# A change to a kernel

A Trainium2 kernel in Tile. Each change is traced through the code before it is run; then its result is given, and at the end why.

## The inputs

From the reference program:

~~~python
D_MODEL = 1024
BATCH = 1
SEQ = 256
DEPTH = 2
REL_BUCKETS = 32
REL_MAX_EXACT = 16
REL_MAX_DIST = 128
ATTN_HEADS = 8
GLA_HEADS = 4
GLA_DK = 64
GLA_DV = 128
GLA_RANK = 16
GLA_TAU = 16.0
GLA_CHUNK = 64
SWA_HEADS = ATTN_HEADS
SWA_KV_HEADS = 2
SWA_DH = 64
SWA_WINDOW = 128
MOBA_HEADS = ATTN_HEADS
MOBA_KV_HEADS = 2
MOBA_DH = 128
MOBA_BLOCK = 256
MOBA_TOPK = 3
MOBA_Q_CHUNK = 32
EPS = 1e-6
A_WIDTH = GLA_HEADS * GLA_DV
B_WIDTH = SWA_HEADS * SWA_DH
C_WIDTH = MOBA_HEADS * MOBA_DH
EVEN_WIDTH = A_WIDTH + B_WIDTH
EVEN_SPLITS = (GLA_HEADS * GLA_DK, GLA_HEADS * GLA_DK, A_WIDTH, GLA_RANK, A_WIDTH,
               B_WIDTH, SWA_KV_HEADS * SWA_DH, SWA_KV_HEADS * SWA_DH, B_WIDTH)
EVEN_COLS = 2832
ODD_SPLITS = (C_WIDTH, MOBA_KV_HEADS * MOBA_DH, MOBA_KV_HEADS * MOBA_DH, C_WIDTH)
ODD_COLS = 2560
N_EVEN = (DEPTH + 1) // 2
N_ODD = DEPTH // 2
PLE_DIM = 256
N_EVEN_2 = (DEPTH + 1) // 2
N_ODD_2 = DEPTH // 2
DA_HEADS = 4
DA_HEAD_DIM = 64
ROPE_THETA = 500000.0
def setup_inputs(seed=0):
    out = dict(first_inputs(seed))
    for name, value in second_inputs(seed + 1).items():
        if name != "x":
            out[name + "_2"] = value
    for name, value in third_inputs(seed + 2).items():
        if name != "x":
            out[name + "_3"] = value
    return out
def setup_inputs(seed=0):
    import zlib
    import numpy as np
    out = dict(_drawn_inputs(seed))
    spreads = {}
    factors = {'c_ln_b_2': 2.748,
     'attn_norm_g_3': 2.7,
     'mla_q_norm_g_3': 8.0,
     'mla_kv_norm_g_3': 8.0,
     'ffn_norm_g_3': 4.087,
     'final_norm_g_3': 2.979}
    for name, (base, spread) in spreads.items():
        noise = np.random.default_rng([zlib.crc32(name.encode()), seed]).standard_normal(out[name].shape)
        drawn = base * np.exp(spread * noise) if base else spread * noise
        out[name] = jnp.asarray(drawn.astype(out[name].dtype))
    for name, factor in factors.items():
        out[name] = (out[name] * factor).astype(out[name].dtype)
    return out
~~~

## The kernel

This version passes the check below. Parts that the changes do not touch are left out, as marked.

~~~python
import itertools
import math
from contextlib import ExitStack, contextmanager
import numpy as np
import concourse.bass as bass
import concourse.tile as tile
from concourse import mybir
F32 = mybir.dt.float32
F32R = mybir.dt.float32r
I32 = mybir.dt.int32
U32 = mybir.dt.uint32
AF = mybir.ActivationFunctionType
ALU = mybir.AluOpType
AX = mybir.AxisListType
PSUM = bass.MemoryType.PSUM
DRAM = bass.MemoryType.DRAM
P = 128
D = 1024
NEG = -1.0e30
FF = 2816
NE = 8
# ... lines 22 to 38 left out
    def put(name, a):
        o, w = PK_OFF[name]
        assert a.shape[1] == w, name
        pk[:a.shape[0], o:o + w] = a
# ... lines 43 to 66 left out
def expert_tiles(I):
    T = np.empty((NE, FF // P * 3 // 2, P, 2 * D), np.float32)
    for e in range(NE):
        n = 0
        for g0 in range(0, FF // P, 4):
# ... lines 72 to 80 left out
def host_layout(I):
    return {
        "moe": expert_tiles(I),
# ... lines 84 to 90 left out
        "positions_2": np.ascontiguousarray(I["positions_2"].reshape(2, P).T),
    }
def t5_bucket(n):
    n = np.maximum(n, 0)
    nf = np.maximum(n, 1).astype(np.float32)
    large = 16 + (np.log(nf / np.float32(16)) / np.float32(math.log(8.0)) * np.float32(16)).astype(np.int32)
    large = np.minimum(large, 31)
    return np.where(n < 16, n, large)
CONSTS = {
# ... lines 100 to 106 stand in the diff
for _g, _l in CONSTS.items():
    _o = 0
    for _n, _w in _l:
        C_OFF[_n] = (_g, _o, _w)
        _o += _w
    C_W[_g] = _o
def constants():
    f = np.float32
    p = np.arange(P)
    C = {g: np.zeros((P, w), f) for g, w in C_W.items()}
    def put(name, a):
        g, o, w = C_OFF[name]
        C[g][:a.shape[0], o:o + w] = a
    put("ident", np.eye(P, dtype=f))
    j = np.arange(256)
    put("caus", np.where(j[None] <= p[:, None] + 128, 0.0, NEG).astype(f))
    g = np.ones((P, 512), f)
    g[:, ::64] = 0.0
    put("gmask", g)
    s, c = p[:, None], p[None]
    put("bd", ((s <= c) & (s // 64 == c // 64)).astype(f))
    put("ones", np.ones((P, P), f))
# ... lines 129 to 134 stand in the diff
    dist = 255 - np.arange(384)
    put("bk_onehot", (t5_bucket(dist)[None] == np.arange(32)[:, None]).astype(f))
    put("bk_mask", np.broadcast_to(np.where(dist >= 0, 0.0, NEG), (8, 384)).astype(f))
    put("wmask", np.where(j[None] > p[:, None], 0.0, NEG).astype(f))
    kk = np.arange(272)
    put("m3", np.where(kk[None] <= 144 + p[:, None], 0.0, NEG).astype(f))
    pos = np.arange(272, dtype=f)
    inv = {n: np.power(f(10000.0), -np.arange(n, dtype=f) / f(n)).astype(f) for n in (32, 16)}
    d = p % 64
    ang = (pos[None] * inv[32][d % 32][:, None]).astype(f).astype(np.float64)
    put("c64", np.cos(ang).astype(f))
    put("s64", (np.where(d >= 32, -1.0, 1.0)[:, None] * np.sin(ang)).astype(f))
# ... lines 147 to 159 left out
class NextX:
# ... lines 161 to 163 left out
        s.pair = k.x_later(tag, later) if later else k.x_pair(tag, [P, 8, width])
# ... lines 165 to 171 left out
    def half(s, i, squares=True):
# ... lines 173 to 183 left out
    def squares(s, i):
        k, nc, h = s.k, s.k.nc, s.k.h
        cs = slice(512 * i, 512 * i + 512)
# ... lines 187 to 193 left out
    def end(s):
# ... lines 195 to 216 left out
class Last:
# ... lines 218 to 221 left out
    def half(s, t):
        k, nc, h = s.k, s.k.nc, s.k.h
        ssq, ms = k.ts(2), k.ts(1)
        cs = [slice(512 * i, 512 * i + 512) for i in range(2)]
# ... lines 226 to 237 left out
    def end(s):
        pass
class RouterX:
    def __init__(s, k, keep):
        s.k, s.keep = k, keep
# ... lines 243 to 248 left out
    def half(s, i, fill=lambda n: None):
# ... lines 250 to 252 left out
        ps = [k.mm([P, 2, 256]) for _ in range(2)]
# ... lines 254 to 269 left out
    def rows(s, i):
        k, nc, h = s.k, s.k.nc, s.k.h
        cs = slice(512 * i, 512 * i + 512)
# ... lines 273 to 276 left out
    def squares(s, i):
        k, nc, h = s.k, s.k.nc, s.k.h
        cs = slice(512 * i, 512 * i + 512)
# ... lines 280 to 284 left out
        s.ones, s.tris = s.keep([P, 128], F32R), s.keep([P, 128], F32R)
        nc.scalar.copy(s.ones, k.c("ones"))
        nc.gpsimd.tensor_tensor(out=s.tris, in0=k.c("trilT"), in1=k.ident, op=ALU.subtract)
    def rms_ops(s):
        k, nc = s.k, s.k.nc
        s.rR, rr = s.keep([P, 2, 2], F32R), s.keep([P, 2])
        ms = k.ts(2)
# ... lines 292 to 295 left out
        yield from k.rsqrt_ops(rr, ms, 2)
        nc.vector.tensor_copy(s.rR[:, :, 0], rr)
        yield
        nc.vector.tensor_tensor(out=s.rR[:, :, 1], in0=rr, in1=s.rR[:, :, 0].bitcast(F32), op=ALU.subtract)
        s.d = s.keep([P, 2])
        nc.vector.tensor_tensor(out=s.d, in0=s.m8[:, :, 1], in1=s.m8[:, :, 0], op=ALU.subtract)
        yield
# ... lines 303 to 310 stand in the diff
        for _ in range(4):
            between()
        for t in range(2):
            nc.vector.max(s.m8[:, t], s.lg[:, t])
        between()
        for t in range(2):
            nc.vector.max_index(ix[:, t], s.m8[:, t], s.lg[:, t])
        between()
        nc.vector.tensor_copy(ixf, ix)
        between()
        nc.vector.tensor_tensor(out=o12, in0=k.c("iota8")[:, None, None, :].to_broadcast([P, 2, 2, 8]),
                                in1=ixf[:, :, 0:2, None].to_broadcast([P, 2, 2, 8]), op=ALU.is_equal)
        between()
        nc.vector.tensor_tensor(out=s.AmR, in0=s.o1, in1=s.o2, op=ALU.add)
# ... lines 325 to 330 stand in the diff
        nc.tensor.matmul(ps[:, 1], lhsT=s.tris, rhs=s.AmR[:, 1], start=False, stop=True, skip_group_check=True)
# ... lines 332 to 372 stand in the diff
            k.nc.sync.dma_start(raw, src[:, cs])
            return raw, kp, w
        at = k.raws[k.nraw % len(k.raws)]
        if i == 0 and isinstance(at, Halves) and n + 1 not in s.early and n + 1 not in s.where:
            raw = at.both(k.nm("raw"))
# ... lines 378 to 384 stand in the diff
        k.nc.sync.dma_start(raw, src[:, cs])
        return raw, kp, w
    def ahead(s, n, pool=None):
        if n not in s.early:
# ... lines 389 to 396 stand in the diff
        while len(s.ready) < s.k.NH and s.n < len(s.todo):
            s.fetch()
        return s.ready.pop(0)
class OfTwo:
    def __init__(s, tiles, i):
        s.tiles, s.i = tiles, i
    def __getitem__(s, k):
        return s.tiles[k // 4][:, k % 4, s.i]
class InTurn:
    def __init__(s, pools):
        s.pools = list(pools)
    def tile(s, shape, dt, tag, name):
        s.pools.append(s.pools.pop(0))
        return s.pools[-1].tile(shape, dt, tag="one", name=name)
    def keep(s):
        s.pools.pop()
# ... lines 413 to 415 left out
    def tile(s, shape, dt, tag, name):
        if s.n % 2 == 0:
            s.t = s.make(name)
        s.n += 1
        return s.t[:, :D] if s.n % 2 else s.t[:, D:]
# ... lines 421 to 426 left out
class K:
    UE = 1024
    def __init__(s, ctx, tc, A):
        s.tc, s.nc, s.A = tc, tc.nc, A
# ... lines 431 to 435 left out
        s.wr, s.wh, s.wl = s.halves(pool("wr", s.NR // 2)), pool("wh", s.NH), pool("wl", s.NH)
# ... lines 437 to 458 left out
        return Halves(lambda name: pool.tile([P, 2 * D], F32, tag="raw", name=name))
# ... lines 460 to 463 left out
    def phase(s, name, b8=0, b4=0, b2=0, b1=0, raw=0, hl=0, ring=None, ps=(("mm", 4), ("acc", 2), ("fil", 2)), extra=()):
        with ExitStack() as st:
            pool = lambda nm, bufs, **kw: st.enter_context(
                s.tc.tile_pool(name=f"{name}_{nm}", bufs=bufs, reuse_waits="tile", **kw))
# ... lines 468 to 485 left out
    def in_order(s):
        bb = s.nc.cur_bb
        ins = bb.bb.instructions
        last = ins[-1] if len(ins) else None
        yield
        assert s.nc.cur_bb is bb
        at = 0
        if last is not None:
            at = next(k for k in reversed(range(len(ins))) if ins[k] is last) + 1
        if s.chain[0] is not bb:
            s.chain = (bb, {})
        for i in ins[at:]:
            if i.engine in (mybir.EngineType.PE, mybir.EngineType.DVE, mybir.EngineType.Activation):
                prev = s.chain[1].get(i.engine)
                if prev is not None:
                    s.tc.add_manual_dep(i, prev, mybir.DependencyInfo(mybir.DependencyClass.NoSync, mybir.DependencyReason.DATA),
# ... lines 502 to 506 left out
    def c(s, name):
        g, o, w = C_OFF[name]
        return s.ct[g][:, o:o + w]
# ... lines 510 to 517 left out
    def nm(s, b):
        s.n += 1
        return f"{b}{s.n}"
    def t8(s, shape, dt=F32):
        return s.b8.tile(shape, dt, tag="b8", name=s.nm("b8_"))
    def t4(s, shape, dt=F32):
        return s.b4.tile(shape, dt, tag="b4", name=s.nm("b4_"))
    def t2(s, shape, dt=F32):
        if s.b2 is None:
            return s.t4(shape, dt)
        return s.b2.tile(shape, dt, tag="b2", name=s.nm("b2_"))
    def t1(s, shape, dt=F32):
        return s.one.tile(shape, dt, name=s.nm("one_"))
    def t1p(s, shape, dt=F32):
        return s.b1.tile(shape, dt, tag="b1", name=s.nm("b1_"))
    def ts(s, n=8, dt=F32):
        return s.sm.tile([P, n], dt, tag="sm", name=s.nm("sm_"))
    def ps(s, tag, shape=(P, 512)):
        return s.psp[tag].tile(list(shape), F32, tag=tag, name=s.nm(tag))
    def mm(s, shape=(P, 512)):
        return s.ps("mm", shape)
    def acc(s, shape=(P, 512)):
        return s.ps("acc", shape)
    def x_later(s, tag, n):
        ts = [s.xp.tile([P, 8 * 272], F32R, tag=f"{tag}{q}", name=s.nm(f"{tag}{q}_")) for q in "hl"]
        return tuple(t[:, n:n + 2048].rearrange("p (a b) -> p a b", a=8) for t in ts)
    def x_pair(s, tag, shape):
        return tuple(s.xp.tile(shape, F32R, tag=f"{tag}{q}", name=s.nm(f"{tag}{q}_")) for q in "hl")
    def load(s, srcs, kper, n, raw=None):
        m = kper * n
        if raw is None:
            raw = s.raws[s.nraw % len(s.raws)].tile([P, s.UE], F32, tag="raw", name=s.nm("raw"))
            s.nraw += 1
        v, o = raw[:, :m].rearrange("p (k n) -> p k n", k=kper), 0
        for src in srcs if isinstance(srcs, tuple) else (srcs,):
            w = src.shape[1]
# ... lines 554 to 560 stand in the diff
            i = s.nhl % len(s.his)
            s.nhl += 1
            hi = s.his[i].tile([P, s.UE], F32R, tag="hi", name=s.nm("hi"))
            lo = s.los[i].tile([P, s.UE], F32R, tag="lo", name=s.nm("lo"))
        else:
            hi, lo = to
        if pad:
# ... lines 568 to 574 stand in the diff
        return v(hi), v(lo)
    def pieces(s, W, k0, kc, c0, n):
        kper = max(1, min(kc, s.UE // n))
        return [(k, W[(k0 + k) * P:(k0 + min(k + kper, kc)) * P, c0:c0 + n], min(kper, kc - k)) for k in range(0, kc, kper)]
    def units(s, W, k0, kc, c0, n, pre=()):
        for part in s.parts(W, k0, kc, c0, n, pre):
            yield from part
    def parts(s, W, k0, kc, c0, n, pre=()):
        for i, (k, src, kp) in enumerate(s.pieces(W, k0, kc, c0, n)):
            raw = pre[i] if i < len(pre) else s.load(src, kp, n)
            hi, lo = s.split(*raw)
            yield [(k + j, hi[:, j], lo[:, j]) for j in range(kp)]
    def mm3(s, out, lh, ll, rh, rl, start, stop, skip=False):
        nc = s.nc
        nc.tensor.matmul(out, lhsT=lh, rhs=rh, start=start, stop=False, skip_group_check=skip)
        nc.tensor.matmul(out, lhsT=ll, rhs=rh, start=False, stop=False, skip_group_check=skip)
        nc.tensor.matmul(out, lhsT=lh, rhs=rl, start=False, stop=stop, skip_group_check=skip)
# ... lines 592 to 608 left out
        for k, hi, lo in s.units(W, 0, kc, c0, n):
# ... lines 610 to 613 left out
        for _ in s.rsqrt_ops(y, ms, n, rows):
# ... lines 615 to 620 left out
        nc.vector.tensor_scalar(ti, ms.bitcast(I32), 1, None, op0=ALU.logical_shift_right)
# ... lines 622 to 625 left out
        for _ in range(3):
# ... lines 627 to 640 left out
    def split_ps(s, hi, lo, ps, scale):
        nc = s.nc
        if scale is None:
            nc.scalar.copy(hi, ps)
            nc.vector.tensor_tensor(out=lo, in0=ps, in1=hi.bitcast(F32), op=ALU.subtract)
        else:
            nc.scalar.activation(hi, ps, AF.Copy, scale=scale)
            nc.vector.scalar_tensor_tensor(lo, ps, scale, hi.bitcast(F32), op0=ALU.mult, op1=ALU.subtract)
# ... lines 649 to 654 left out
        ps = s.mm([P, 2, P])
# ... lines 656 to 658 left out
            nc.tensor.matmul(ps[:, t], lhsT=s.c("ones"), rhs=dg[:, t], start=(t == 0), stop=True, skip_group_check=True)
# ... lines 660 to 668 left out
        for nb in range(2):
# ... lines 670 to 681 left out
    def probs(s, q, k, add, heads, init, st, ns=(128, 256)):
        nc = s.nc
        mx, neg, sm = st
        E = [s.t2([P, 2, n]) for n in ns]
        c0 = 2 * heads[0]
        ps = [s.mm([P, sum(ns)]) for _ in heads]
# ... lines 688 to 712 left out
    def ahead(s, n, first, second, depth=2):
        got = [first(i) for i in range(min(depth, n))]
# ... lines 715 to 718 left out
    def attend(s, q, k, v, add, init, st, O, meta=None):
        nc = s.nc
        m = 0 if meta is None else 16
        def first(j):
            E = s.probs(q, k, add, (2 * j, 2 * j + 1), init, st, (128 + m, 256 + m))
            if m:
                for t in range(2):
                    nc.gpsimd.tensor_copy(meta[:, t, 2 * j:2 * j + 2], E[t][:, :, :m])
            return E
        def second(j, E):
            PT = [s.probs_T(E[0][:, i, m:], E[1][:, i, m:], i) for i in range(2)]
            for i in range(2):
                h = 2 * j + i
                nc.tensor.matmul(O[0][:, h], lhsT=PT[i][:, 0], rhs=v(h, 0), start=(h == 0), stop=False, skip_group_check=True)
                nc.tensor.matmul(O[1][:, h], lhsT=PT[i][:, 1], rhs=v(h, 0), start=(h == 0), stop=False, skip_group_check=True)
                nc.tensor.matmul(O[1][:, h], lhsT=PT[i][:, 2], rhs=v(h, 1), start=False, stop=False, skip_group_check=True)
# ... lines 735 to 737 left out
    def head_norm(s, ops, gate=None, rg=None):
# ... lines 739 to 770 left out
        ps = s.mm()
# ... lines 772 to 795 left out
    def even(s):
        nc, A = s.nc, s.A
        h = s.h
        W = A["w_in_even"][0]
        X = s.x.pair
        ad = s.mm()
        ag = [s.acc(), s.acc()]
        for k, hi, lo in s.units(W, 0, 8, 1024, 528):
# ... lines 804 to 835 left out
        nc.scalar.activation(az, az, AF.Exp, scale=-1.0)
# ... lines 837 to 846 left out
        nc.scalar.activation(eb, bsf, AF.Exp, scale=1.0 / 16)
        nc.scalar.activation(enb, bsf, AF.Exp, scale=-1.0 / 16)
        dlf = dl.rearrange("p a b -> p (a b)")
        nc.scalar.activation(dlf, dlf, AF.Exp, scale=1.0 / 16)
# ... lines 851 to 903 left out
        ops = []
# ... lines 905 to 928 left out
        half = lambda h_: slice(h_ % 2 * 64, h_ % 2 * 64 + 64)
# ... lines 930 to 937 left out
        _, neg, sm = st
# ... lines 939 to 955 left out
    def odd(s):
        nc, A = s.nc, s.A
        h = s.h
        W = A["w_in_odd"][0]
        X, r = s.x.pair, s.x.r
        kps, vp = s.mm([P, 2, 256]), s.acc([P, 2, 256])
        for k, hi, lo in s.units(W, 0, 8, 1024, 512):
# ... lines 963 to 978 left out
        def first(j):
            return s.probs(lambda h_, t: qT[:, h_, t * P:(t + 1) * P], lambda h_, n: kT[:, h_ // 4, :n],
                           lambda h_, t: s.Bm[:, h_, 128 * (1 - t):], (2 * j, 2 * j + 1), lambda h_, t: -3.0e38, st)
        def second(j, E):
            nc.vector.reciprocal(rs[:, 4 * j:4 * j + 4], st[2][:, 4 * j:4 * j + 4])
            for t in range(2):
                for i in range(2):
                    c = 4 * j + 2 * t + i
                    if t == 0:
                        nc.scalar.activation(E[t][:, i], E[t][:, i], AF.Copy, scale=rs[:, c:c + 1])
                    else:
                        nc.vector.tensor_scalar(E[t][:, i], E[t][:, i], rs[:, c:c + 1], None, op0=ALU.mult)
            PT = [s.probs_T(E[0][:, i], E[1][:, i], i) for i in range(2)]
            o = s.acc([P, 2, 256])
            for i in range(2):
                vv = lambda c: cv[:, c, j // 2 * 128:j // 2 * 128 + 128]
                nc.tensor.matmul(o[:, i], lhsT=vv(0), rhs=PT[i][:, 0:2], start=(i == 0), stop=False, skip_group_check=True)
                nc.tensor.matmul(o[:, i, 128:], lhsT=vv(1), rhs=PT[i][:, 2], start=False, stop=True, skip_group_check=True)
            nc.scalar.activation(oT[:, 2 * j:2 * j + 2], o, AF.Copy, scale=0.5)
# ... lines 998 to 1017 left out
        nblocks = FF // P
        groups = [(0, 2)] + [(g, 4) for g in range(2, nblocks, 4)]
        def second(g0, nblk, hp):
            end = g0 + nblk == nblocks
            us = s.units(w2, g0, nblk, 0, D)
            for group in ([list(us)] if end else [[u] for u in us]):
                for a in range(2):
                    for b in range(2):
                        t, nb = (a, b) if nx.rows else (b, a)
                        cs = slice(nb * 512, (nb + 1) * 512)
                        for k, hi, lo in group:
                            s.mm3(o[t][nb], hp[0][:, k, t * P:(t + 1) * P], hp[1][:, k, t * P:(t + 1) * P],
                                  hi[:, cs], lo[:, cs], g0 + k == 0, g0 + k == nblocks - 1)
                        if end:
                            nc.vector.scalar_tensor_tensor(h[:, t, cs], o[t][nb], x.r[:, t:t + 1], h[:, t, cs], op0=ALU.mult, op1=ALU.add)
                    if end:
                        nx.half(a)
        for g0, nblk in groups:
# ... lines 1036 to 1058 left out
    def ple_pre(s, i, pT, pp, tag, nbs=(0, 1)):
        for nb in nbs:
# ... lines 1061 to 1063 left out
    def halve(s, pp, nb, o, ts=(0, 1)):
        for t in ts:
            s.nc.scalar.activation(pp[:, t, nb * 512:(nb + 1) * 512], o[t], AF.Copy, scale=0.5)
    def ple(s, i, x, pp, nx, pre=((), ()), tags=("acc", "acc")):
        nc, A = s.nc, s.A
# ... lines 1069 to 1071 left out
        for nb in range(2):
# ... lines 1073 to 1088 left out
        ang, k, t, sn, cs = (s.t1([P, 16]) for _ in range(5))
# ... lines 1090 to 1093 left out
        rest = 2 * math.pi
# ... lines 1095 to 1100 left out
        nc.scalar.activation(t, ang, AF.Sin, scale=0.5)
# ... lines 1102 to 1104 left out
    def c0(s):
        nc, A = s.nc, s.A
        h = s.h
        W = A["a_w_in_2"][0]
        s.first_x(s.p("ln_mix0"), "final_gain")
        X, r = s.x.pair, s.x.r
        sn, cs = s.trig()
        lam, la, sub8 = s.ts(2), s.t1([P, 1]), s.t1([P, 1])
        lt = s.t2([P, 64])
        lp = s.p_of_phase("lam")
# ... lines 1115 to 1124 left out
            o = [s.ps(("acc", "fil")[i]) for _ in range(2)]
# ... lines 1126 to 1154 left out
        ops = [s.acc([P, 4, 128]), s.acc([P, 4, 128])]
        st = s.stats(8)
        rs = s.t1([P, 16])
        half = lambda m: slice(m % 2 * 64, m % 2 * 64 + 64)
        def first(hh):
            return s.probs(lambda m, t: qT[half(m), m // 2, t * P:(t + 1) * P], lambda m, n: kT[half(m), m // 2, :n],
                           lambda m, t: s.c("caus")[:, 128 * (1 - t):], (2 * hh, 2 * hh + 1), lambda m, t: -3.0e38, st)
        def second(hh, E):
            r4 = rs[:, 4 * hh:4 * hh + 4]
            nc.vector.reciprocal(r4, st[2][:, 4 * hh:4 * hh + 4])
            nc.vector.tensor_scalar(r4[:, 1:4:2], r4[:, 1:4:2], la, None, op0=ALU.mult)
            for t in range(2):
                e1, e2 = E[t][:, 0], E[t][:, 1]
                nc.scalar.activation(e2, e2, AF.Copy, scale=r4[:, 2 * t + 1:2 * t + 2])
                nc.vector.scalar_tensor_tensor(e1, e1, r4[:, 2 * t:2 * t + 1], e2, op0=ALU.mult, op1=ALU.subtract)
            PT = s.probs_T(E[0][:, 0], E[1][:, 0], hh)
            vv = lambda c: v[:, c, hh * P:(hh + 1) * P]
            nc.tensor.matmul(ops[0][:, hh], lhsT=PT[:, 0], rhs=vv(0), start=(hh == 0), stop=True, skip_group_check=True)
            nc.tensor.matmul(ops[1][:, hh], lhsT=PT[:, 1], rhs=vv(0), start=(hh == 0), stop=False, skip_group_check=True)
            nc.tensor.matmul(ops[1][:, hh], lhsT=PT[:, 2], rhs=vv(1), start=False, stop=True, skip_group_check=True)
# ... lines 1175 to 1200 left out
    def block2a(s):
        with s.tc.tile_pool(name="b2a_pp", bufs=1) as ppp:
            pp = ppp.tile([P, 2, D], F32, name="pp")
# ... lines 1204 to 1212 left out
    def block2b(s):
        with ExitStack() as st:
            pool = lambda nm, bufs, **kw: st.enter_context(s.tc.tile_pool(name="b2b_" + nm, bufs=bufs, **kw))
            ring, kp = s.halves(pool("xr", 5)), pool("pp", 1)
            b4 = [pool(f"b4{i}", 1, reuse_waits="tile") for i in range(4)]
            xw, xt = pool("xw", 1), pool("xt", 1)
            keep = lambda shape, dt=F32: kp.tile(shape, dt, name=s.nm("keep"))
            pq = InTurn([pool("pq", 1, reuse_waits="tile")])
            ps = [pool(f"ps{i}", 1, space=PSUM, reuse_waits="tile") for i in range(8)]
            with s.phase("gm", b8=2, b2=2, ring=(ring, 10), ps=dict(mm=InTurn(ps[:4]), acc=InTurn(ps[4:6]), fil=InTurn(ps[6:]))):
                s.b4 = InTurn(b4)
                s.consts("cm", kp)
                nc = s.nc
                nc.gpsimd.memset(keep([P, 72]), 0.0)
                t = xt.tile([P, 4, 256], F32R, tag="raw", name=s.nm("pT"))
                pT = s.ple_in(1, (t[:, 0:2], t[:, 2:4]))
                units, rest, pp = s.gm(pT, pq, keep, xw.tile([P, 8, 128], F32, tag="raw", name=s.nm("wst")))
# ... lines 1230 to 1236 stand in the diff
                s.b4 = InTurn(b4)
                nx, pre = s.moe(units, ring, rest)
                s.b4 = InTurn(b4)
                s.x3()
                s.b4 = InTurn(b4[1:])
                s.ple(1, nx, pp, s.x, pre, ("acc", "ab"))
    def ple_fill(s, i, pT, tags, out, w0):
        w = [s.split(*s.load(s.A["ple_proj_2"][i][:, nb * 512:(nb + 1) * 512], 2, 512),
                     to=None if nb else [w0[:, q] for q in range(2)]) for nb in range(2)]
        yield
        for nb, (hi, lo) in enumerate(w):
            o = [s.ps(tags[nb]) for _ in range(2)]
            out.append(o)
# ... lines 1250 to 1253 left out
    def gm(s, pT, pq, keep, wst):
        nc, A = s.nc, s.A
        h = s.h
        s.first_x(s.p("ln_mix1"))
        X, r = s.x.pair, s.x.r
        W = A["c_w_in_2"][0]
# ... lines 1260 to 1262 left out
            o = [s.ps(("acc", "fil")[pn % 2]) for _ in range(2)]
# ... lines 1264 to 1272 left out
                nc.gpsimd.tensor_tensor(out=wst, in0=wst, in1=s.c("trilT")[:, None, :].to_broadcast([P, 8, 128]), op=ALU.mult)
# ... lines 1274 to 1301 left out
        units = Units(s)
        for n in range(4, 7):
            units.ahead(n, s.b4)
        sums = []
# ... lines 1306 to 1309 left out
        for nb in range(2):
# ... lines 1311 to 1319 left out
            if nb == 0:
                x.half(0)
# ... lines 1322 to 1324 left out
            with s.in_order():
                units.fetch()
                units.fetch()
                x.half(1, fill)
                x.squares(1)
                x.rows(1)
                x.route(fill)
# ... lines 1332 to 1338 stand in the diff
    def moe(s, units, ring, rest):
        nc, A, tc = s.nc, s.A, s.tc
        x = s.x
        s.experts(units, rest)
        w = A["ple_gate_2"][1]
        raws, s.raws = s.raws, [s.wr]
# ... lines 1345 to 1352 stand in the diff
        nx.half(0)
# ... lines 1354 to 1367 stand in the diff
                cs = slice((j + c) * P, (j + c + 1) * P)
# ... lines 1369 to 1376 stand in the diff
                nc.tensor.transpose(ps[:, t * P:(t + 1) * P], G[:, t, i].bitcast(F32), s.ident)
            for t in range(2):
                nc.tensor.matmul(ps[:, 256:258], lhsT=G[:, t, i], rhs=x.rR[:, t], start=(t == 0), stop=(t == 1), skip_group_check=True)
# ... lines 1380 to 1386 stand in the diff
        after = []
        def piece():
            for a in [a for a in after if a[0] == 0]:
                after.remove(a)
                a[1]()
            for a in after:
# ... lines 1393 to 1407 stand in the diff
            hp = (s.yp if last else s.hp).tile([P, 2, 4, 128], F32R, tag="hp", name=s.nm("hp"))
            g.hp = [hp[:, q] for q in range(2)]
            s.split_ps(g.hp[0][:, :g.n], g.hp[1][:, :g.n], ps[:, :g.n], None)
        def scatter(g, nb, t, Yp):
            cs = slice(nb * 512, (nb + 1) * 512)
# ... lines 1413 to 1419 stand in the diff
                g.y.extend(s.acc() for _ in range(2))
            us = [units.take() for _ in range(2)] if end else None
            for u in range(1 if end else g.n):
# ... lines 1423 to 1432 stand in the diff
                            s.split_ps(Yp[0][:, 0], Yp[0][:, 1], g.y[nb], None)
                        if last:
                            put()
                        else:
                            after.append([4 * nb + 1, put])
                        for t in range(2):
                            after.append([0 if last else 4 * nb + 3 + t, lambda nb=nb, t=t, Yp=Yp: scatter(g, nb, t, Yp[0])])
                if u in hooks:
                    hooks[u]()
                piece()
# ... lines 1443 to 1459 stand in the diff
                            for _ in x.rms:
                                pass
                        units.fetch()
                        todo[1]()
# ... lines 1464 to 1506 stand in the diff
        with s.in_order():
            work(rest)
    def rope_T(s, ps, ct, st, perm, out, scale=1.0):
        nc = s.nc
        m, n = ps.shape[1], ps.shape[2]
        a, b = s.t2([P, m, n]), s.t2([P, m, n])
        bc = lambda x: x[:, None, :].to_broadcast([P, m, n])
        nc.vector.scalar_tensor_tensor(b, ps, scale, bc(st), op0=ALU.mult, op1=ALU.mult)
        nc.vector.scalar_tensor_tensor(a, ps, scale, bc(ct), op0=ALU.mult, op1=ALU.mult)
# ... lines 1516 to 1518 left out
    def rope_tok(s, e, x, c, sn, outs=None):
        rows, g, half = x.shape[0], x.shape[1], x.shape[2] // 2
# ... lines 1521 to 1556 left out
        nc, A = s.nc, s.A
        s.x = s.next_x(s.p("attn_norm"), "final_norm_2", width=272, off=16)
        X = s.x.pair
# ... lines 1560 to 1572 left out
    def mix3(s):
        nc, A = s.nc, s.A
        h = s.h
        s.consts("c3")
        W = A["w_in_3"][0]
# ... lines 1578 to 1585 left out
        X, r = s.x.pair, s.x.r
# ... lines 1587 to 1667 left out
        o = [[s.ps(tg, [P, 384]) for _ in range(2)] for tg in ("acc", "fil")]
# ... lines 1669 to 1685 left out
        (_, hi, lo), = s.units(A["w_ukv_3"][0], 0, 1, 0, 1024)
# ... lines 1687 to 1739 left out
        half = lambda h_: slice(h_ % 2 * 64, h_ % 2 * 64 + 64)
# ... lines 1741 to 1756 left out
    I = {k: np.asarray(v) for k, v in inputs.items()}
# ... lines 1758 to 1763 left out
    arrays, A = {}, {}
# ... lines 1765 to 1767 left out
        A[name] = nc.dram_tensor(f"in_{name}_dram", a.shape, mybir.dt.from_np(a.dtype), kind="ExternalInput").ap()
# ... lines 1769 to 1773 left out
~~~

## The check

Each version is built for the chip and then run in the instruction-level simulator with its race detector on. The run must end, and the outputs must be finite and agree with the reference within bounds. A version can fail by a data race, a semaphore race, a deadlock, NaN or inf, wrong values, a read of memory that it has not written, or a refusal by the build. The simulator fills memory that was never written with NaN and refuses most reads of bytes that still belong to an earlier tile. Tile gives a tile its slot at its first write; tiles of one tag take their slots in the order in which the code first writes them, while other ready work may be reordered; a deadlock over slots is found when the kernel is built. The race detector takes semaphore waits and drains, with what follows from them, as order. Queue order serves between TensorE's matmuls and transposes, except in the row-tile case below; on another engine it does not order a compute instruction's write after an earlier compute instruction's read, whatever the distance. It also counts as data races, when nothing orders them, two engines on one PSUM bank and 32-partition quadrant, reads included; two matmuls from different row tiles of one tiling mode into one bank and quadrant; and two Pool instructions in which different Q7 cores both read or both write the same 16 partitions, the cores being counted from each operand's start partition. A wait on an engine's compute instruction covers its earlier compute instructions. Most reads of SBUF or PSUM bytes last written under another tensor's name are refused, padding included.

## Change 1, to the kernel above

~~~diff
--- before.py
+++ after.py
@@ -100,7 +100,7 @@
     "ck": [("ident", 128), ("caus", 256), ("ones", 128), ("invf", 8)],
     "ce": [("gmask", 512), ("bd", 128), ("swap64", 128)],
     "cr": [("bk_onehot", 384), ("bk_mask", 384), ("wmask", 256)],
-    "cm": [("trilT", 128), ("iota128", 128), ("iota8", 8)],
+    "cm": [("trilT", 128), ("iota128", 128), ("iota8", 8), ("iota64", 128), ("fold", 64), ("rank", 8)],
     "c3": [("m3", 272), ("c64", 272), ("s64", 272), ("swap32", 128), ("tq", 288), ("sel", 128), ("hm", 8)],
 }
 C_OFF, C_W = {}, {}
@@ -129,6 +129,9 @@
     invf = (f(500000.0) ** (-np.arange(0, 16, 2, dtype=f) / f(16))).astype(f)
     put("invf", np.broadcast_to(invf, (P, 8)))
     put("iota128", np.broadcast_to(1 + np.arange(P, dtype=f), (P, P)))
+    put("iota64", np.broadcast_to(1 + np.arange(P, dtype=f) % 64, (P, P)))
+    put("fold", (s % 64 == np.arange(64)[None]).astype(f))
+    put("rank", np.broadcast_to(np.where(np.arange(8) < 2, 8192 - 1024 * np.arange(8), 1024 - np.arange(8) / 16).astype(f), (P, 8)))
     put("iota8", np.broadcast_to(np.arange(8, dtype=f), (P, 8)))
     put("swap64", (c == (s + 64) % 128).astype(f))
     put("trilT", (s <= c).astype(f))
@@ -303,8 +306,10 @@
         nc.vector.scalar_tensor_tensor(s.d, s.d, 0.5, rr, op0=ALU.mult, op1=ALU.mult)
     def route(s, fill):
         k, nc, keep = s.k, s.k.nc, s.keep
-        s.m8, ix, ixf = keep([P, 2, 8]), keep([P, 2, 8], U32), keep([P, 2, 8])
-        o12, s.AmR, s.pos = keep([P, 2, 2, 8]), keep([P, 2, 8], F32R), keep([P, 2, 8])
+        s.m8, ix, s.ixf = keep([P, 2, 8]), keep([P, 2, 8], U32), keep([P, 2, 8])
+        ixf = s.ixf
+        s.o12, s.AmR, s.pos = keep([P, 2, 2, 8]), keep([P, 2, 8], F32R), keep([P, 2, 8])
+        o12 = s.o12
         s.o1, s.o2 = o12[:, :, 0], o12[:, :, 1]
         s.rms = s.rms_ops()
         between = lambda: next(s.rms, None)
@@ -325,6 +330,9 @@
         between()
         between()
         fill(3)
+        s.slots()
+    def slots(s):
+        k, nc = s.k, s.k.nc
         ps = k.mm([P, 2, 8])
         nc.tensor.matmul(ps[:, 0], lhsT=s.tris, rhs=s.AmR[:, 0], start=True, stop=True, skip_group_check=True)
         nc.tensor.matmul(ps[:, 1], lhsT=s.ones, rhs=s.AmR[:, 0], start=False, stop=False, skip_group_check=True)
@@ -332,41 +340,65 @@
         nc.vector.scalar_tensor_tensor(s.pos, ps, 1.0, s.AmR.bitcast(F32), op0=ALU.add, op1=ALU.mult)
     def gates(s):
         k, nc = s.k, s.k.nc
-        s.gt = s.keep([P, 2, 8])
-        th, g1, g2 = k.ts(2), k.ts(2), k.ts(2)
+        s.gt, s.g12 = s.keep([P, 2, 8]), s.keep([P, 2, 2])
+        th = k.ts(2)
         nc.scalar.activation(th, s.d, AF.Tanh)
-        nc.vector.tensor_scalar(g1, th, -0.5, 0.5, op0=ALU.mult, op1=ALU.add)
-        nc.vector.tensor_scalar(g2, th, 0.5, 0.5, op0=ALU.mult, op1=ALU.add)
-        for t in range(2):
-            nc.vector.tensor_scalar(s.gt[:, t], s.o1[:, t], g1[:, t:t + 1], None, op0=ALU.mult)
-            nc.vector.scalar_tensor_tensor(s.gt[:, t], s.o2[:, t], g2[:, t:t + 1], s.gt[:, t], op0=ALU.mult, op1=ALU.add)
+        for i, c in enumerate((-0.5, 0.5)):
+            nc.vector.tensor_scalar(s.g12[:, i], th, c, 0.5, op0=ALU.mult, op1=ALU.add)
+        s.shares()
+    def shares(s):
+        nc = s.k.nc
+        for t in range(2):
+            nc.vector.tensor_scalar(s.gt[:, t], s.o1[:, t], s.g12[:, 0, t:t + 1], None, op0=ALU.mult)
+            nc.vector.scalar_tensor_tensor(s.gt[:, t], s.o2[:, t], s.g12[:, 1, t:t + 1], s.gt[:, t], op0=ALU.mult, op1=ALU.add)
+    def counts(s):
+        pc = s.k.mm([P, 8])
+        for t in range(2):
+            s.k.nc.tensor.matmul(pc, lhsT=s.ones, rhs=s.AmR[:, t], start=(t == 0), stop=(t == 1))
+        return pc
+    def order(s):
+        k, nc = s.k, s.k.nc
+        s.ci, s.ix = s.keep([P, 1], I32), s.keep([P, 8], U32)
+        key, top, by = k.ts(8), k.ts(8), k.ts(8)
+        nc.vector.tensor_tensor(out=key, in0=k.c("rank"), in1=s.counts(), op=ALU.subtract)
+        nc.vector.max(top, key)
+        nc.vector.max_index(s.ix, top, key)
+        nc.vector.tensor_copy(by, s.ix)
+        nc.vector.tensor_tensor(out=s.o12, in0=by[:, None, None, :].to_broadcast([P, 2, 2, 8]),
+                                in1=s.ixf[:, :, 0:2, None].to_broadcast([P, 2, 2, 8]), op=ALU.is_equal)
+        nc.vector.tensor_tensor(out=s.AmR, in0=s.o1, in1=s.o2, op=ALU.add)
+        s.shares()
     def count(s):
         k, nc = s.k, s.k.nc
-        s.ci, cf, pc = s.keep([P, 1], I32), s.keep([P, 1]), k.mm([P, 8])
-        for t in range(2):
-            nc.tensor.matmul(pc, lhsT=s.ones, rhs=s.AmR[:, t], start=(t == 0), stop=(t == 1))
-        nc.vector.tensor_reduce(cf, pc, axis=AX.X, op=ALU.max)
-        nc.vector.tensor_copy(s.ci, cf)
+        cf, top = k.ts(8), k.ts(1)
+        nc.vector.tensor_scalar(cf, s.counts(), -128.0, None, op0=ALU.add)
+        nc.vector.tensor_scalar(cf[:, 2:4], cf[:, 2:4], 64.0, None, op0=ALU.add)
+        nc.vector.tensor_reduce(top, cf, axis=AX.X, op=ALU.max)
+        nc.vector.tensor_scalar(top, top, 0.0, None, op0=ALU.max)
+        nc.vector.tensor_copy(s.ci, top)
+    def experts(s):
+        s.of = [0, 1] + [s.k.nc.values_load(s.ix[0:1, c:c + 1].bitcast(I32), engines=[mybir.EngineType.SP], min_val=0, max_val=NE - 1)
+                         for c in range(2, NE)]
+PAIRS = ((0, 1), (2, 4), (5, 6), (3, 7))
+NARROW = (2, 3)
+GROUPS = [(g, min(4, FF // P - g)) for g in range(0, FF // P, 4)]
+TURNS = [(pair, i, g, n) for pair in PAIRS
+         for i, (g, n) in [(i, g) for g in GROUPS[:-2] for i in range(2)] + [(i, g) for i in range(2) for g in GROUPS[-2:]]]
 class Units:
     def __init__(s, k):
-        T = k.A["moe"]
         s.k, s.early, s.where, s.n, s.loaded, s.ready = k, {}, {}, 0, 0, []
         s.todo = []
         todo2 = []
-        for e in range(NE):
-            u = 0
-            for g0 in range(0, FF // P, 4):
-                n = min(4, FF // P - g0)
-                for i in range(2 * n):
-                    s.todo.append((T[e, u + i // 2], i % 2, 8 // n, n * P, i % n * (8 // n)))
-                u += n
-                s.todo += todo2
-                todo2 = [(T[e, u + i // 2], i % 2, 1, D, g0 + i) for i in range(n)]
-                u += n // 2
+        for pair, i, g0, n in TURNS:
+            c, u = pair[i], g0 // 4 * 6
+            s.todo += [(c, u + j // 2, j % 2, 8 // n, n * P, j % n * (8 // n)) for j in range(2 * n)]
+            s.todo += todo2
+            todo2 = [(c, u + n + j // 2, j % 2, 1, D, g0 + j) for j in range(n)]
         s.todo += todo2
     def load(s, n, pool=None):
-        src, i, kp, w, _ = s.todo[n]
+        c, u, i, kp, w, _ = s.todo[n]
         k, cs = s.k, slice(i * D, i * D + D)
+        src = k.A["moe"][c if c < 2 else k.x.of[c], u]
         s.loaded = max(s.loaded, n + 1)
         if pool is not None:
             raw = pool.tile([P, D], F32, tag="raw", name=k.nm("raw"))
@@ -378,7 +410,7 @@
             k.nc.sync.dma_start(raw, src)
             k.nraw += 2
             s.loaded = max(s.loaded, n + 2)
-            s.early[n + 1] = (raw[:, D:], *s.todo[n + 1][2:4])
+            s.early[n + 1] = (raw[:, D:], *s.todo[n + 1][3:5])
             return raw[:, :D], kp, w
         raw = at.tile([P, D], F32, tag="raw", name=k.nm("raw"))
         k.nraw += 1
@@ -389,8 +421,10 @@
             s.early[n] = s.load(n, pool)
     def fetch(s):
         if s.n < len(s.todo):
-            hi, lo = s.k.split(*(s.early.pop(s.n, None) or s.load(s.n, s.where.get(s.n))))
-            _, _, kp, _, c = s.todo[s.n]
+            k = s.k
+            hi, lo = k.split(*(s.early.pop(s.n, None) or s.load(s.n, s.where.get(s.n))),
+                             sub=k.nc.gpsimd if s.n % 8 == 7 else k.nc.vector)
+            *_, kp, _, c = s.todo[s.n]
             s.ready.append([(c + j, hi[:, j], lo[:, j]) for j in range(kp)])
             s.n += 1
     def take(s):
@@ -554,7 +588,7 @@
             s.nc.sync.dma_start(v[:, :, o:o + w], src.rearrange("(k p) n -> p k n", p=P))
             o += w
         return raw, kper, n
-    def split(s, raw, kper, n, pad=0, to=None):
+    def split(s, raw, kper, n, pad=0, to=None, sub=None):
         nc = s.nc
         m = kper * n
         if to is None:
@@ -568,7 +602,7 @@
             nc.gpsimd.memset(hi[:, m:m + pad].bitcast(F32), 0.0)
             nc.gpsimd.memset(lo[:, m:m + pad].bitcast(F32), 0.0)
         nc.scalar.copy(hi[:, :m], raw[:, :m])
-        nc.vector.tensor_tensor(out=lo[:, :m], in0=raw[:, :m], in1=hi[:, :m].bitcast(F32), op=ALU.subtract)
+        (sub or nc.vector).tensor_tensor(out=lo[:, :m], in0=raw[:, :m], in1=hi[:, :m].bitcast(F32), op=ALU.subtract)
         if pad:
             return hi[:, :m + pad], lo[:, :m + pad]
         v = lambda t: t[:, :m].rearrange("p (k n) -> p k n", k=kper)
@@ -1230,7 +1264,7 @@
                 at = s.nraw % len(s.raws)
                 sp = s.spare()
                 raws = s.raws[at:] + s.raws[:at] + [sp] * 4 + [xw, xt]
-            with s.phase("moe", b1=3, ps=dict(mm=InTurn(ps[:2]), ab=InTurn(ps[2:6]), acc=InTurn(ps[6:])), extra=(("bx", 4),)):
+            with s.phase("moe", b1=3, ps=dict(mm=InTurn(ps[:2]), ab=InTurn(ps[2:4]), acc=InTurn(ps[4:])), extra=(("bx", 4),)):
                 s.raws = raws
                 s.sh, s.hp, s.yp = [InTurn([b4[i]]) for i in (0, 1, 3)]
                 units.where = {units.loaded + len(raws) + i: p for i, p in enumerate((s.yp, InTurn(b4[2:3])))}
@@ -1332,7 +1366,7 @@
                 for _ in fills:
                     pass
         pp = pq.tile([P, 2, D], F32, tag="pp", name=s.nm("pp"))
-        rest = [lambda nb=nb, t=t: s.halve(pp, nb, sums[nb], (t,)) for nb in range(2) for t in range(2)] + [x.count]
+        rest = [lambda nb=nb, t=t: s.halve(pp, nb, sums[nb], (t,)) for nb in range(2) for t in range(2)] + [x.order, x.slots, x.count, x.experts]
         units.ahead(3)
         units.ahead(7, s.b4)
         return units, rest, pp
@@ -1345,8 +1379,9 @@
         pre = [[s.load(src, kp, 512) for _, src, kp in s.pieces(w, 0, 8, nb * 512, 512)] for nb in range(2)]
         cnt = nc.values_load(x.ci[0:1, 0:1], min_val=0, max_val=256)
         s.raws = [ring]
-        with tc.If(cnt > P):
+        with tc.If(cnt > 0):
             nc.vector.tensor_scalar(x.pos, x.pos, -128.0, None, op0=ALU.add)
+            nc.vector.tensor_scalar(x.pos[:, :, 2:4], x.pos[:, :, 2:4], 64.0, None, op0=ALU.add)
             s.experts(Units(s))
         s.raws = raws
         nx = s.next_x(s.p("ln_ple1"), tag="Y")
@@ -1354,14 +1389,21 @@
         nx.half(1)
         nx.end()
         return nx, pre
-    def gather(s, e):
+    def gather(s, pair, narrow):
         nc, x = s.nc, s.x
         G, GT = s.t1p([P, 2, 2, P], F32R), s.t1p([P, 2, 256], F32R)
-        X = [[s.bx.tile([P, 4, 2, P], F32R, tag="bx", name=s.nm("bx")) for _ in range(2)] for _ in range(2)]
+        bx = lambda shape: s.bx.tile(shape, F32R, tag="bx", name=s.nm("bx"))
+        half = [c in narrow for c in pair]
+        if any(half):
+            X = [[bx([P, 8, P]) for _ in range(1 if half[i] else 2)] for i in range(2)]
+            ops = X
+        else:
+            X = [[bx([P, 4, 2, P]) for _ in range(2)] for _ in range(2)]
+            ops = [[OfTwo(X[q], i) for q in range(2)] for i in range(2)]
         def onehots():
             for t in range(2):
-                nc.vector.tensor_tensor(out=G[:, t], in0=s.c("iota128")[:, None, :].to_broadcast([P, 2, P]),
-                                        in1=x.pos[:, t, e:e + 2, None].to_broadcast([P, 2, P]), op=ALU.is_equal)
+                for i, c in enumerate(pair):
+                    nc.vector.tensor_scalar(G[:, t, i], s.c("iota64" if half[i] else "iota128"), x.pos[:, t, c:c + 1], None, op0=ALU.is_equal)
         def chunks(j):
             ps = s.mm([P, 2, 256])
             for c in range(2):
@@ -1369,8 +1411,16 @@
                 for n, (t, q) in enumerate(((0, 0), (1, 0), (0, 1), (1, 1))):
                     nc.tensor.matmul(ps[:, c], lhsT=x.N[q][:, t, cs], rhs=G[:, t].rearrange("p i n -> p (i n)"),
                                      start=(c == 0 and n == 0), stop=(n == 3), skip_group_check=True)
-            hi, lo = (X[q][j // 4][:, j % 4:j % 4 + 2].rearrange("p k i n -> p k (i n)") for q in range(2))
-            s.split_ps(hi, lo, ps, None)
+            if not any(half):
+                hi, lo = (X[q][j // 4][:, j % 4:j % 4 + 2].rearrange("p k i n -> p k (i n)") for q in range(2))
+                s.split_ps(hi, lo, ps, None)
+                return
+            for i in range(2):
+                if half[i]:
+                    hi, lo = (X[i][0][:, j:j + 2, 64 * q:64 * q + 64] for q in range(2))
+                else:
+                    hi, lo = (X[i][q][:, j:j + 2] for q in range(2))
+                s.split_ps(hi, lo, ps[:, :, P * i:P * i + hi.shape[2]], None)
         def slots(i):
             ps, r = s.mm([P, 258]), s.ts(1)
             for t in range(2):
@@ -1380,7 +1430,7 @@
             nc.vector.tensor_reduce(r, ps[:, 256:258], axis=AX.X, op=ALU.add)
             nc.scalar.copy(GT[:, i], ps[:, :256])
             return r, GT[:, i]
-        return [onehots] + [lambda j=j: chunks(j) for j in range(0, 8, 2)], [[OfTwo(X[q], i) for q in range(2)] for i in range(2)], slots
+        return [onehots] + [lambda j=j: chunks(j) for j in range(0, 8, 2)], ops, slots
     def experts(s, units, rest=None):
         nc, h, x = s.nc, s.h, s.x
         nblocks = FF // P
@@ -1393,15 +1443,35 @@
                 a[0] -= 1
         class Group:
             pass
+        def prods(g, out, x, hi, lo, start, stop):
+            if len(x) == 1:
+                nc.tensor.matmul(out, lhsT=x[0], rhs=hi, start=start, stop=False)
+                nc.tensor.matmul(out, lhsT=x[0], rhs=lo, start=False, stop=stop)
+            else:
+                s.mm3(out, *x, hi, lo, start, stop)
         def first(g, X, out, hooks):
             n = g.n * P
             for u in range(g.n):
                 for k, hi, lo in units.take():
-                    s.mm3(out[:, :n], X[0][k], X[1][k], hi, lo, k == 0, k == 7)
+                    prods(g, out[:, :n], [x[k] if isinstance(x, OfTwo) else x[:, k] for x in X], hi, lo, k == 0, k == 7)
                 if u in hooks:
                     hooks[u]()
                 piece()
         def turn(g, last=False):
+            if g.narrow:
+                ps, n = s.mm([P, 2, 4, 64]), g.n
+                for q in range(2):
+                    for c in range(n):
+                        nc.tensor.matmul(ps[:, q, c], lhsT=g.sh[:, q, c * P:(c + 1) * P], rhs=s.c("fold"),
+                                         start=(q == 0 and c == 0), stop=True, skip_group_check=True)
+                hp = s.hp.tile([P, 4, 2, 64], F32R, tag="hp", name=s.nm("hp"))
+                g.hp = [hp.rearrange("p c q n -> p c (q n)")]
+                sl, hd = (g.sh[:, q, :n * 64].rearrange("p (c n) -> p c n", n=64) for q in range(2))
+                nc.scalar.activation(sl, ps[:, 0, :n], AF.Silu)
+                nc.vector.tensor_tensor(out=hd, in0=ps[:, 1, :n], in1=sl, op=ALU.mult)
+                nc.scalar.copy(hp[:, :n, 0], hd)
+                nc.vector.tensor_tensor(out=hp[:, :n, 1], in0=hd, in1=hp[:, :n, 0].bitcast(F32), op=ALU.subtract)
+                return
             ps = s.mm([P, 4, 128])
             for c in range(g.n):
                 nc.tensor.transpose(ps[:, c], g.hd[:, c * P:(c + 1) * P], s.ident)
@@ -1413,7 +1483,7 @@
             ps = s.mm()
             for q in range(2):
                 nc.tensor.matmul(ps, lhsT=g.GT[:, t * P:(t + 1) * P], rhs=Yp[:, q], start=(q == 0), stop=(q == 1))
-            nc.vector.scalar_tensor_tensor(h[:, t, cs], ps, x.gt[:, t, g.e:g.e + 1], h[:, t, cs], op0=ALU.mult, op1=ALU.add)
+            nc.vector.scalar_tensor_tensor(h[:, t, cs], ps, x.gt[:, t, g.c:g.c + 1], h[:, t, cs], op0=ALU.mult, op1=ALU.add)
         def second(g, hooks):
             end = g.g0 + g.n == nblocks
             if g.g0 == 0:
@@ -1423,10 +1493,10 @@
                 group = us[0] + us[1] if end else units.take()
                 for nb in range(2):
                     for k, hi, lo in group:
-                        s.mm3(g.y[nb], g.hp[0][:, k - g.g0], g.hp[1][:, k - g.g0], hi[:, nb * 512:(nb + 1) * 512],
-                              lo[:, nb * 512:(nb + 1) * 512], k == 0, k == nblocks - 1)
+                        cs = slice(nb * 512, (nb + 1) * 512)
+                        prods(g, g.y[nb], [a[:, k - g.g0] for a in g.hp], hi[:, cs], lo[:, cs], k == 0, k == nblocks - 1)
                     if end:
-                        last = g.e + 1 == NE
+                        last = g.c == PAIRS[-1][1]
                         Yp = []
                         def put(nb=nb, Yp=Yp):
                             Yp.append(((s.sh, s.hp)[nb] if last else s.yp).tile([P, 2, 512], F32R, tag="yp", name=s.nm("yp")))
@@ -1443,17 +1513,23 @@
         def silu(g):
             n = g.n * P
             g.sh = s.sh.tile([P, 2, 512], F32, tag="sh", name=s.nm("sh"))
-            nc.scalar.activation(g.sh[:, 0, :n], g.a[:, :n], AF.Silu, scale=g.r)
+            nc.scalar.activation(g.sh[:, 0, :n], g.a[:, :n], AF.Copy if g.narrow else AF.Silu, scale=g.r)
         def hidden(g):
             n = g.n * P
             g.hd = g.sh[:, 1]
-            nc.vector.scalar_tensor_tensor(g.hd[:, :n], g.b[:, :n], g.r, g.sh[:, 0, :n], op0=ALU.mult, op1=ALU.mult)
+            if g.narrow:
+                nc.scalar.activation(g.hd[:, :n], g.b[:, :n], AF.Copy, scale=g.r)
+            else:
+                nc.vector.scalar_tensor_tensor(g.hd[:, :n], g.b[:, :n], g.r, g.sh[:, 0, :n], op0=ALU.mult, op1=ALU.mult)
+        narrow = () if rest is None else NARROW
         def work(rest):
-            prev, nxt = None, s.gather(0)
-            for e in range(NE):
-                if e % 2 == 0:
+            prev, nxt = None, s.gather(PAIRS[0], narrow)
+            late = rest or [lambda: None] * 8
+            for at, (pair, i, g0, n) in enumerate(TURNS):
+                if i + g0 == 0:
                     todo, X, slots = nxt
-                    if e == 0:
+                    y, got = [[], []], [[], []]
+                    if at == 0:
                         todo[0]()
                         if rest is not None:
                             nc.scalar.activation(s.ts(1), x.ssq[:, 0:1], AF.Silu)
@@ -1464,43 +1540,41 @@
                         todo[2]()
                         if rest is not None:
                             x.gates()
-                y, got = [], []
-                for g0 in range(0, nblocks, 4):
-                    g = Group()
-                    g.e, g.g0, g.n, g.y = e, g0, min(4, nblocks - g0), y
-                    end = g0 + g.n == nblocks
-                    hooks = {}
-                    if prev is not None:
-                        hooks[0] = lambda g=prev: turn(g)
-                    if g0 == 0 and e == 0:
-                        late = rest or [lambda: None] * 5
-                        hooks = {0: todo[3], 1: lambda: (todo[4](), late[2]()), 2: lambda: (late[3](), got.extend(slots(0)))}
-                    elif g0 == 0:
-                        hooks[1] = lambda: got.extend(slots(e % 2))
-                    if end and e % 2 == 1 and e + 1 < NE:
-                        nxt = s.gather(e + 1)
-                        hooks[1] = nxt[0][0]
-                    g.a = s.ps("ab")
-                    if g0 == 4 and e == 0:
-                        hooks = {0: late[0], 1: late[1], 2: hooks[0]}
-                    first(g, X[e % 2], g.a, hooks)
-                    g.r, g.GT = got
-                    begin = e + g0 == 0
-                    if not begin:
-                        silu(g)
-                    g.b = s.ps("ab")
-                    first(g, X[e % 2], g.b, {1: lambda g=g: silu(g)} if begin else {})
-                    hidden(g)
-                    hooks = {}
-                    if end and e + 1 == NE:
-                        hooks[1] = lambda g=g: turn(g, True)
-                    elif end and e % 2 == 1:
-                        hooks = dict(enumerate(nxt[0][1:]))
-                    if g0 == 4 and e == 0:
-                        hooks[1] = late[4]
-                    if prev is not None:
-                        second(prev, hooks)
-                    prev = g
+                g = Group()
+                g.c, g.g0, g.n, g.y = pair[i], g0, n, y[i]
+                g.narrow = g.c in narrow
+                end = g0 + n == nblocks and i == 1
+                give = lambda i=i: got[i].extend(slots(i))
+                hooks = {}
+                if prev is not None:
+                    hooks[0] = lambda g=prev: turn(g)
+                if at == 0:
+                    hooks = {0: todo[3], 1: lambda: (todo[4](), late[2]()), 2: lambda: (late[3](), give())}
+                elif at == 1:
+                    hooks = {0: late[0], 1: lambda: (late[1](), give()), 2: hooks[0]}
+                elif g0 == 0:
+                    hooks[1] = give
+                if end and pair != PAIRS[-1]:
+                    nxt = s.gather(PAIRS[PAIRS.index(pair) + 1], narrow)
+                    hooks[1] = nxt[0][0]
+                g.a = s.ps("ab")
+                first(g, X[i], g.a, hooks)
+                g.r, g.GT = got[i]
+                if at:
+                    silu(g)
+                g.b = s.ps("ab")
+                first(g, X[i], g.b, {} if at else {1: lambda g=g: silu(g)})
+                hidden(g)
+                hooks = {}
+                if end and pair == PAIRS[-1]:
+                    hooks[1] = lambda g=g: turn(g, True)
+                elif end:
+                    hooks = dict(enumerate(nxt[0][1:]))
+                if 2 <= at <= 5:
+                    hooks[1] = late[2 + at]
+                if prev is not None:
+                    second(prev, hooks)
+                prev = g
             second(prev, {})
             while after:
                 piece()
~~~

### Trace

1. The diff in order.
- CONSTS and `constants()`: "cm" gains `iota64` (128), `fold` (64) and `rank` (8).
- `route`: keeps `ixf` and `o12`; the position matmuls move into `slots`.
- `gates`/`shares`/`counts`/`order`/`count`/`experts`: new keeps `g12`, `ix`; `sm` and `mm` tiles; SP registers `of`.
- `PAIRS`, `NARROW`, `GROUPS`, `TURNS`, `Units`: six-field tuples, dynamic DRAM index.
- `split`: optional Pool subtract for every eighth unit.
- moe phase: `ab` is `ps[2:4]`, `acc` is `ps[4:]`.
- `rest`: eight entries. `If(cnt > 0)`: shifts of 128 or 64.
- `gather`: one `bx` tile for a narrow column.
- `prods`, `turn`, `silu`, `hidden`: a narrow path through `fold`.
- `work`: 48 interleaved turns in place of 8 experts in sequence.

2. Constants and order. The `rank` keys are 8192-n0, 7168-n1, then 1024-c/16-n. With n at most 256 they are exact and distinct in fp32. `max` therefore puts 0, 1 first and then the others, smallest count first. `o12` compares `by` with `ixf`, so columns 0 and 1 keep their contents and rewriting `AmR`, `gt` and `pos` leaves the running pair's values alone. `key` has one PSUM input. `s.ix` is written by `max_index` before `values_load` reads it. This closes.

3. Are loads with `x.of` traced before `x.experts`? Pair (0,1) has 2 x 66 = 132 units. `late[7]` runs at turn 5, after some 60 units plus `NH` ready. The `c if c < 2` branch needs no register before unit 132. How `values_load` builds inside `in_order` is not printed.

4. Unit tuples: (c, u, half, kp, w, off). `[3:5]` gives kp, w, and `*_, kp, _, c` gives kp and off. For g0=20, n=2, u=30: rows 30, 31, then 32; 33 rows in all. The indices agree.

5. Pool subtract: `raw`, `hi` and `lo` are SBUF and all start at partition 0. The Trainium skill bars Pool from PSUM; no PSUM operand is here. Closed.

6. Narrow arithmetic. `iota64` matches slots n and n+64. X holds hi in columns 0-63 and lo in 64-127, so rows n and n+64 of `g.a` add to the full product. `fold` sums them after scaling by `r`, which is duplicated too. `hp` is again hi and lo halves, and `GT`, with both rows set, adds them in `scatter`. In the bank `ps[:, q, c]` only the first matmul has `start`; the rest find cleared bits and overwrite, the rule in the Trainium skill's page "PSUM — Partial Sum Buffer". Values agree.

7. Overflow. The second smallest of six columns is at most 512/5, about 102, so 38 remain after 64; wide columns leave at most 128. The wide pass covers both. Closed.

8. PSUM in `work`. Turn k writes `g.a` to ps2 and `g.b` to ps3; `silu` and `hidden` free them in the same turn. `acc`: y of i=0 takes ps4, ps5 at turn 1, and y of i=1 takes ps6, ps7 at turn 2. The halving of `sums` is traced at turns 0 and 1, before those writes. Pair 1 takes ps4, ps5 at turn 13, after turn 9's expert was put. Closed.

9. `b1` has three slots: at turn 12 `GT0`, `G1` and `GT1` are live, since `G0` ended with `slots(1)` at turn 1. Closed.

10. `yp` is `InTurn([b4[3]])`, one pool with one buffer and one tag. Writers: `put`, and `hp` when `turn(g, True)` runs (`s.yp if last else s.hp`). Can the two meet now that column 3 ends only two turns before column 7? The final turns are 44: c=3 g16; 45: c=3 g20; 46: c=7 g16; 47: c=7 g20.

11. By hand. `second(45)` runs in turn 46. `last` is `g.c == 7`, false for 3, so `after` gets P0:1, S00:3, S01:4, P1:5, S10:7, S11:8. Its closing `piece` leaves 0, 2, 3, 4, 6, 7.
- Turn 47, `first(a)`, n=2: piece runs P0, leaving S00 1, S01 2, P1 3, S10 5, S11 6; the next leaves 0, 1, 2, 4, 5.
- `first(b)`: piece runs S00; the next runs S01, leaving P1 0, S10 2, S11 3.
- `second(46)`, n=4, u=0: piece runs P1, which writes the second `Yp` into the only `yp` slot; S10 1, S11 2.
- u=1: `if u in hooks: hooks[u]()` runs before `piece()`, and `hooks[1]` is `turn(g, True)`. Its `split_ps` writes `hp` in `yp`.
- u=2: S10 runs. u=3: S11 runs. These are the reads of that `Yp`.

12. Can the scheduler move S10 and S11 ahead of the `hp` write? `mm` has two banks, taken in turn. `turn(g, True)` takes one, call it A, and writes the transposes. S10 takes B, S11 takes A. S11's matmul needs A released, hence `split_ps` finished on `ps`. `split_ps` begins with `nc.scalar.copy(hi, ps)` into `hp`, which needs the `yp` slot, hence S11's matmul, the last reader of `Yp`, done. The cycle is closed by slots alone: hp write -> release of Yp -> S11 matmul -> bank A -> hp write. `in_order` also chains PE, DVE and ACT in code order, so the transposes take A before S11.

13. Is a second buffer hidden anywhere? `b4 = [pool(f"b4{i}", 1, reuse_waits="tile") for i in range(4)]` gives one, and `InTurn.tile` uses tag "one" for every request. In the earlier code the expert before the last finished its scatters during the last expert's many turns; here turn 47 has only two units in each `first`, too few to drain eight counts. Column 7 is wide, so `turn` does take the branch with `s.yp`.

14. Weighing. The arithmetic, indices and PSUM assignment hold on the printed lines. The unseen items, SBUF growth of about 1 KiB and the register load, carry some risk. The wait cycle at turn 47 exists on every schedule and is found when slots are assigned at build, so a deadlock is forecast.

Verdict before the run: it deadlocks (chance of passing: 5 in 100).

### Result

The version deadlocked.

~~~text
DeadlockException: Deadlock detected!
Tile hp2844_13537 (needed by I-13538, InstTensorCopy from kernel.py::678) is waiting for a slot of tag 'one' of pool 'b2b_b43' (bufs=1); all of that tag's slots are held by yp2839_13519.
Tile mm2848_13560 (needed by I-13561, InstMatmult from kernel.py::1485) is waiting for a slot of tag 'one' of pool 'b2b_ps0' (bufs=1); all of that tag's slots are held by mm2843_13534.
Tile raw2861_13607 (needed by I-13608, InstDMACopy from kernel.py::588) is waiting for a slot of tag 'raw' of pool 'wr' (bufs=4); all of that tag's slots are held by raw2840_13522, raw2855_13598, raw2857_13601, raw2859_13604.
If the tiles on a line above must be live at the same time, raise bufs= for their tag or give some of them another tag.
  line 1844, in kernel: with tile.TileContext(nc) as tc:
~~~

## Trying a fix

Steps 10 to 12 found this fault: `hp2844` waits in pool `b2b_b43`, held by `yp2839`; `mm2848`, a scatter's tile, waits in `b2b_ps0`, held by `mm2843`. The raw line is likely downstream. Column 3's pending scatters must be traced before the last `turn`.

~~~diff
--- before.py
+++ after.py
@@ -1473,4 +1473,6 @@
                 nc.vector.tensor_tensor(out=hp[:, :n, 1], in0=hd, in1=hp[:, :n, 0].bitcast(F32), op=ALU.subtract)
                 return
+            while last and after:
+                piece()
             ps = s.mm([P, 4, 128])
             for c in range(g.n):
~~~

At turn 47 `P1` has run at u=0, so three `piece` calls empty `after`: both scatters read `Yp` and release the `yp` slot before `hp` is written. They need only the two `mm` banks, which `h` updates free, and no new memory. `turn` runs so in both passes. Turns 11, 23 and 35 have eight pieces, enough for all counts. The remaining risk is a race or value fault in the narrow path or the Pool subtract that the deadlock hid. Chance of passing: 75 in 100.

The patched version passed the check.

The pass confirms that the scatters, traced before the last `turn`, break the cycle; it says nothing of a chip, where the patched version was not run. The patch cures the fault and gives up only spacing: two scatters move ahead of the last `turn` and of units 2 and 3 of `second(46)`. The try's "must be traced before the last `turn`" is too strict: a free slot of its own for the last `hp` would also break this cycle. Whether `b4[2]` could give that slot rests partly on left-out lines. That the raw line is downstream stays likely.

## Why change 1 failed

A tile of a tag whose slots are all held waits until the last use of a holder is done. The message shows two such waits with bufs=1, for `hp2844` and for `mm2848`; the code shows that each holder's last reader comes behind the other wait. Before the change the preceding expert's scatters drained during expert 7's six groups, well before `turn(g, True)`; `TURNS` leaves column 7 only two turns after column 3's end.

On a chip. The build stops while the instructions are being ordered, so no program exists and nothing reaches a chip.

The trace in hindsight. Steps 10 to 12 decided it: the countdown, the one-buffer `yp` shared by `Yp` and `hp`, and the two `mm` banks. Step 3 has a wrong number, with no bearing on the verdict: `todo2` lags one turn, so the last two second-matrix units of pair (0, 1) come after the first units of column 2, and a register is needed from unit 130, not 132; turn 5 is still well before that. Step 10's list of writers leaves out the early raw that `units.where` sends to `s.yp`, which plays no part in the cycle. Steps 3, 8 and 14 leaned on left-out lines (`values_load` inside `in_order`, where `sums` lives, SBUF room); the patched version's pass, with those lines unchanged, settles them for the simulator. The trace named no second fault, and the run showed none. The message's line on `wr` was not foreseen.

To carry over. When a change reorders work around deferred readers, recount when each of them is traced, the last trips included. For each new tile whose tag may have all its slots held, whatever the number of buffers, check that the late reader of some holder does not itself need a slot, in SBUF or PSUM, that is freed only after the new tile is written.
